# A change to a kernel

A Trainium2 kernel in raw Bass. Each change is traced through the code before it is run; then its result is given, and at the end why.

## The inputs

From the reference program:

~~~python
D_MODEL = 1024
BATCH = 1
SEQ = 256
DEPTH = 2
GRID_W = 64
CTX_LEN = 256
HEAD_DIM = 64
ATTN_SCALE = HEAD_DIM ** -0.5
BLOCK = 128
N_MIX_HEADS = D_MODEL // HEAD_DIM
A_HEADS = N_MIX_HEADS // 2
A_KV_HEADS = A_HEADS // 4
A_WINDOW = 128
B_HEADS = N_MIX_HEADS - A_HEADS
NA_KH_MAX = 8
NA_KW = 16
NA_QCOLS = 16
NA_KCOLS = 32
C_HEADS = D_MODEL // (2 * HEAD_DIM)
C_VDIM = 2 * HEAD_DIM
ROPE_THETA = 10000.0
ROPE_AXIS_DIM = HEAD_DIM // 2
FF_DIM = 256 * math.ceil(8 * D_MODEL / (3 * 256))
N_EXPERTS = 8
TOP_K = 2
EXPERT_FF = 7 * D_MODEL // 2
LN_EPS = 1e-5
N_EVEN = (DEPTH + 1) // 2
N_ODD = DEPTH // 2
DN_ALPHA = (2 * DEPTH) ** 0.25
DN_BETA = (8 * DEPTH) ** -0.25
MASK_VALUE = -1e30
A_Q = A_HEADS * HEAD_DIM
A_KV = A_KV_HEADS * HEAD_DIM
B_W = B_HEADS * HEAD_DIM
AB_SPLITS = [A_Q, A_Q + A_KV, A_Q + 2 * A_KV, A_Q + 2 * A_KV + B_W, A_Q + 2 * A_KV + 2 * B_W]
AB_IN = A_Q + 2 * A_KV + 3 * B_W
AB_OUT = A_Q + B_W
C_QK = C_HEADS * 2 * HEAD_DIM
~~~

The reference program's inputs, by name, type and shape:

~~~text
x: float32 [1, 256, 1024]
c: float32 [1, 1024]
ctx: float32 [1, 256, 1024]
c_ctx: float32 [1024]
w_mod: float32 [2, 1024, 6144]
b_mod: float32 [2, 6144]
ln_g: float32 [2, 2, 1024]
ln_b: float32 [2, 2, 1024]
w_in_ab: float32 [1, 1024, 2304]
w_out_ab: float32 [1, 1024, 1024]
sink_a: float32 [1, 8]
rpb_b: float32 [1, 8, 15, 31]
w_in_c: float32 [1, 1024, 3072]
w_out_c: float32 [1, 1024, 1024]
lam_c: float32 [1, 4, 64]
subln_c: float32 [1, 128]
w_ffn_up: float32 [1, 1024, 5632]
w_ffn_down: float32 [1, 2816, 1024]
w_router: float32 [1, 1024, 8]
w_exp_up: float32 [1, 8, 1024, 7168]
w_exp_down: float32 [1, 8, 3584, 1024]
~~~

## The kernel

This version passes the check below. Parts that the changes do not touch are left out, as marked.

~~~python
import math
from contextlib import ExitStack
import numpy as np
import concourse.bass as bass
from concourse import mybir
F32 = mybir.dt.float32
F32R = mybir.dt.float32r
U32 = mybir.dt.uint32
I32 = mybir.dt.int32
ALU = mybir.AluOpType
ACT = mybir.ActivationFunctionType
AX = mybir.AxisListType
P = 128
D = 1024
KT = D // P
SEQ = 256
CTX = 256
BLK = 4
TOK = BLK * P
DEPTH = 2
HD = 64
GRID_W = 64
# ... lines 23 to 27 left out
KH_MAX = 8
NKW = 16
# ... lines 30 to 35 stand in the diff
EPS = 1e-5
ALPHA = (2 * DEPTH) ** 0.25
SCALE = HD ** -0.5
MASK = -1e30 / SCALE
LAM_INIT = 0.8 - 0.6 * math.exp(-0.3)
# ... lines 41 to 47 stand in the diff
DR = 2 * ROWS - 1
DC = 2 * NKW - 1
ZL = 2 * GRID_W - 1
C_ID, C_ROT, C_MA, C_MB, C_COS, C_SIN, C_IOTA, C_ADD = 0, 128, 256, 768, 832, 1088, 1344, 1352
C_ALL = 1354
# ... lines 53 to 56 left out
NC = NE * PARTS
# ... lines 58 to 77 left out
    col = (np.arange(P) % GRID_W)[:, None]
# ... lines 79 to 82 left out
    half = HD // 2
# ... lines 84 to 115 left out
def trunk(nc, x, ctx_in, vecs, consts, item_consts, w_mod, ln_g, ln_b, w_in_ab, w_out_ab, sink_a, rpb, w_in_c,
          w_out_c, lam_c, subln, w_up, w_down, w_router, w_eup, w_edown, out):
    ctx = ExitStack()
    with ctx:
        base = 16512
        def sb(name, shape, dt, off):
            return nc.alloc_sbuf_tensor_at(name, shape, dt, offset=base + off)
        def sem(name):
            return ctx.enter_context(nc.semaphore(name))
        K = 1024
        X = sb("X", [P, BLK, D], F32, 0)
        HH = sb("HH", [P, KT, TOK], F32R, 16 * K)
        HL = sb("HL", [P, KT, TOK], F32R, 32 * K)
        ROWS_AT = sb("ROWS_AT", [P, KT, TOK], F32, 32 * K)
        RAW = sb("RAW", [P, RING, CW], F32, 48 * K)
        WH = sb("WH", [P, 2, CW], F32R, 80 * K)
        WL = sb("WL", [P, 2, CW], F32R, 96 * K)
        CN = sb("CN", [P, C_ALL], F32, 112 * K)
# ... lines 134 to 140 stand in the diff
        LAMP = sb("LAMP", [P, 4 * HD], F32, o); o += 1024
        SUBC = sb("SUBC", [P, 1], F32, o); o += 32
        SM = sb("SM", [P, 384], F32, o); o += 1536
        IDX = sb("IDX", [P, 8], U32, o); o += 32
        R0 = 125 * K
        assert o <= R0, o
        F = sb("F", [P, KT, TOK], F32, R0)
# ... lines 148 to 154 left out
        PT = sb("PT", [P, 2, 512], F32, R0 + 74 * K)
        PT0 = sb("PT0", [P, 4, 512], F32, R0 + 74 * K)
# ... lines 157 to 166 stand in the diff
        TMP = sb("TMP", [P, 512], F32, R0 + 80 * K)
        WR = sb("WR", [P, KT, NE], F32, R0 + 81 * K + 1024)
# ... lines 169 to 191 left out
        GATE3 = sb("GATE3", [P, D], F32, 16 * K)
        TMP3 = sb("TMP3", [P, 512], F32, 20 * K)
# ... lines 194 to 212 left out
        ACC = [sb(f"ACC{i}", [P, 512], F32, at) for i, at in enumerate((108 * K, 110 * K, R0 + 82624, o))]
# ... lines 214 to 216 left out
        SU = lambda g: SM[:, 32 + (g % 2) * 4:36 + (g % 2) * 4]
# ... lines 218 to 224 left out
        ST6 = SM[:, 96:144].rearrange("p (b s) -> p b s", b=4)
        MV = SM[:, 144:152].rearrange("p (b s) -> p b s", b=4)
        SV = SM[:, 152:156]
        SQ = SM[:, 156:160]
        RS = SM[:, 160:164]
        NMR = SM[:, 164:168]
# ... lines 231 to 242 left out
        PS = ctx.enter_context(nc.psum_tensor("PS", [P, 8, 512], F32))
        fbias = nc.dram_tensor("bias_rows", [B_HEADS * DR, GRID_W, ZL], F32, kind="Internal").ap()
        ident = CN[:, C_ID:C_ID + P]
        def mod_row(n):
            return ROWS_AT[:, n % 2 * 4:n % 2 * 4 + 4, TOK - P:TOK]
        chunks = []
# ... lines 249 to 253 left out
        for n0 in (0, 256, 512, 768, 1024, 1280, 1536):
# ... lines 255 to 257 left out
        C_OUT0 = len(chunks)
        for nh in range(2):
            for kh in range(2):
                move_chunk(w_out_ab[0], nh * 512, kh)
        C_UP = len(chunks)
        for st in range(FT // 2):
# ... lines 264 to 271 stand in the diff
            stat_chunk(wc, i * 256)
        for nh in range(2):
# ... lines 274 to 276 left out
        for nh in range(2):
            for kh in range(2):
                move_chunk(w_out_c[0], nh * 512, kh)
        C_MOE = len(chunks)
        loads = []
# ... lines 282 to 288 stand in the diff
        assert m_next == DEPTH * N_MOD
        pos = {("mod", m): m for m in range(2 * MOD_PRE)}
        pos.update({key: 2 * MOD_PRE + i for i, key in enumerate(loads)})
        def raw(kind, c):
            return RAW[:, pos[kind, c] % RING, :]
# ... lines 294 to 301 stand in the diff
        s_wr = sem("router_weights_landed")
# ... lines 303 to 305 left out
        s_modused = sem("mod_chunk_used")
# ... lines 307 to 312 stand in the diff
        s_modrow = sem("mod_row_copied")
        s_modcol = sem("mod_columns_in_psum")
        s_modc = sem("mod_columns_ready")
# ... lines 316 to 320 left out
        s_hps = sem("h_transposed")
        s_hf = sem("h_modulated")
        s_hr = sem("h_split")
# ... lines 324 to 326 left out
        s_rope = sem("rope_done")
# ... lines 328 to 346 left out
        s_gate = sem("gate_rows_ready")
        s_lnr = sem("norm_rows_landed")
        s_lnr3 = sem("last_norm_rows_landed")
        s_yps = sem("sublayer_out_in_psum")
        s_yread = sem("sublayer_out_read")
        s_var = sem("variance_ready")
        s_std = sem("deviation_ready")
        s_rs = sem("norm_scale_ready")
        s_xh = sem("normalised_block")
        s_ln = sem("norm_block_done")
        s_up = sem("up_in_psum")
        s_silg = sem("ffn_silu_done")
        s_mul = sem("ffn_product_done")
        s_gh = sem("ffn_hi_ready")
        s_gl = sem("ffn_lo_ready")
        s_dn = sem("ffn_down_chunk_done")
# ... lines 363 to 405 left out
        s_lame = sem("lambda_exp_done")
# ... lines 407 to 413 stand in the diff
        def n_keys(l, b):
            return CTX if l == 0 and b < 2 else TOK
# ... lines 416 to 419 left out
        def turn1_bank(q, half):
            return ((0, 1), (6, 7))[q][half]
        def osb1(q):
# ... lines 423 to 433 stand in the diff
            if g < 2:
# ... lines 435 to 477 left out
        used = []
        t, kh_n, y_n = 0, 0, 0
        for l in range(2):
# ... lines 481 to 484 left out
            for nh in range(2):
                kh_n += 1
                y_n += len(ln_blocks(2 * l))
# ... lines 488 to 494 stand in the diff
            slot = q % MRING
# ... lines 496 to 508 left out
        def count_load(eng):
            eng.wait_ge(s_tab, 1)
# ... lines 511 to 517 stand in the diff
                sp.dma_start(raw("mod", m), w_mod[l, nb, kh]).then_inc(landed("mod", m)[0], 16)
            for c in range(2 * MOD_PRE):
                if c >= RING:
                    sp.wait_ge(s_modused, c - RING + 1)
                load_mod(c)
            order_of = {v: k for k, v in pos.items()}
            for what, c in loads:
                before, cb = order_of[pos[what, c] - RING]
                sp.wait_ge(s_lo if before == "weight" else s_modused, cb + 1)
# ... lines 527 to 552 left out
        def _(gp):
# ... lines 554 to 579 left out
            for p in range(3):
# ... lines 581 to 584 left out
                gp.dma_start(LNR[:, 0, :], ln_g[p // 2, p % 2].partition_broadcast(P)).then_inc(s_lnr, 16)
                gp.dma_start(LNR[:, 1, :], ln_b[p // 2, p % 2].partition_broadcast(P)).then_inc(s_lnr, 16)
# ... lines 587 to 590 left out
        def _(pe):
            mm = nc.tensor.matmul
            def mm3(ps, ah, al, bh, bl, start, stop):
# ... lines 594 to 601 stand in the diff
                    at = (n % NB_MOD * 4 + j) * 2
                    last = mm(PS[:, bank, at:at + 2], mod_row(n)[:, j, :], CN[:, C_ADD:C_ADD + 2],
                              start=True, stop=True)
                return last
            def mod_half(n, kh, bank):
                pe.wait_ge(*landed("mod", 2 * n + kh))
                w = kview("m", raw("mod", 2 * n + kh))
                for k in range(4):
                    last = mm(PS[k * LANE:(k + 1) * LANE, bank, :], ST[:, kh * 4 + k, :], w[:, k, :],
                              start=(kh == 0), stop=(kh == 1))
                last.then_inc(s_modused, 1)
            def mod_rows(n0, n1, bank):
                for n in range(n0, n1):
                    if n - n0 >= 2:
                        pe.wait_ge(s_modrow, n - 1)
                    for kh in range(2):
                        mod_half(n, kh, n % 2)
# ... lines 619 to 628 stand in the diff
            def h_phase(h):
                bs = ln_blocks(h) if h == 3 else (0, 1, 2, 3)
                if h == 0:
                    pe.wait_ge(s_x, 64)
                    pe.wait_ge(s_modc, 1)
                else:
# ... lines 635 to 655 stand in the diff
                return c % 2
            def rope(l, i, tiles):
                for n, tt, j in rope_tiles(l, i):
                    pe.wait_ge(s_qdr, tiles)
                    if n >= 2:
                        pe.wait_ge(s_rope, n - 1)
                    mm(PS[:, 6 + n % 2, 0:SEQ], CN[:, C_ROT:C_ROT + P], tt[:, j, CTX:TOK],
                       start=True, stop=True).then_inc(s_rps, 1)
            def project(l):
# ... lines 665 to 672 left out
                def standing(w, cols, toks):
# ... lines 674 to 680 stand in the diff
                    return fill
                def plain(n0):
# ... lines 683 to 834 left out
                turn_block(1)
# ... lines 836 to 847 stand in the diff
                            tk = slice(b * P, (b + 1) * P)
# ... lines 849 to 852 left out
                            if kh == 1:
                                last.then_inc(s_yps, 1)
                        if kh == 0:
# ... lines 856 to 895 stand in the diff
                pe.wait_ge(s_wr, 16)
                pe.wait_ge(s_cm, 16)
                for i in range(2):
                    for k in range(KT):
                        last = mm(PS[:, i, 0:NE], F[:, k, (2 + i) * P:(3 + i) * P], WR[:, k, :],
# ... lines 901 to 932 left out
            def experts():
# ... lines 934 to 1095 left out
                pe.wait_ge(s_gev, n_it * KT + KT)
                pe.wait_ge(s_y, n_it * 10 + 10)
                gates(3)
                pe.wait_ge(s_gate, 12)
                scatter(0, 6)
                scatter(1, 7)
            h_phase(0)
# ... lines 1103 to 1113 stand in the diff
            h_phase(3)
# ... lines 1115 to 1117 left out
        def _(act):
            fn = nc.scalar.activation
            done = [0]
            def split(upto):
                for c in range(done[0], min(upto, C_MOE)):
# ... lines 1123 to 1129 stand in the diff
                fn(ST[:, :, s], VT[:, 96 + 8 * s:104 + 8 * s], ACT.Silu).then_inc(s_silu, 1)
            def mod_row_out(n, bank):
                act.wait_ge(s_modused, 2 * n + 2)
                fn(mod_row(n), PS[:, bank, :].rearrange("p (j q) -> p j q", j=4), ACT.Copy)\
                    .then_inc(s_modrow, 1)
            for n in range(MOD_PRE):
                mod_row_out(n, n % 2)
            act.wait_ge(s_lam, 1)
# ... lines 1138 to 1146 stand in the diff
                        last = fn(F[:, dt, lo:lo + 256], PS[:, dt % 4, lo:lo + 256], ACT.Identity,
                                  bias=MODC[:, l, seg * 8 + dt, s:s + 1],
                                  scale=MODC[:, l, (seg + 1) * 8 + dt, s:s + 1])
                    last.then_inc(s_hf, 1)
# ... lines 1151 to 1245 left out
            def gates(p):
                n = (0, 4, 8, 10)[p]
                for s in ((0, 1) if p < 2 else (1,)):
# ... lines 1249 to 1274 stand in the diff
                else:
# ... lines 1276 to 1287 stand in the diff
                for j in range(2):
                    act.wait_ge(s_up, 4 * st + j + 1)
                    if st >= 1:
                        act.wait_ge(s_mul, 2 * st - 1 + j)
# ... lines 1292 to 1312 stand in the diff
                act.wait_ge(s_gx, i + 1)
                fn(EV[:, 1:2], EV[:, 0:1], ACT.Exp).then_inc(s_ge, 1)
            act.wait_ge(*used[C_MOE - 1])
            def gathered(i, dt):
                act.wait_ge(s_gat, i * KT + (dt + 1))
                ps = PS[:, 7 if dt % 2 == 0 else 1, 0:SLOTS]
                shift, scale = MODC[:, 1, 24 + dt, 0:1], MODC[:, 1, 32 + dt, 0:1]
# ... lines 1320 to 1429 left out
        def _(dve):
# ... lines 1431 to 1435 left out
            def link(ins):
                ins.then_inc(chain_sem[0], 1)
                chain[0] += 1
                dve.wait_ge(chain_sem[0], term[0] + chain[0])
# ... lines 1440 to 1450 stand in the diff
            prod = SM[:, 240:368].rearrange("p (a c) -> p a c", a=2)
            link(v.tensor_tensor(prod, lp[:, :, 0, :], lp[:, :, 1, :], ALU.mult))
            v.reduce_sum(LT[:, 0:2], prod, AX.X).then_inc(s_lam, 1)
            link(v.tensor_scalar(SUBC[:, :], SUBC[:, :], 1.0 - LAM_INIT, None, ALU.mult))
            for l in range(DEPTH):
                for seg in (1, 4):
                    at = VT[:, l * 48 + seg * 8:l * 48 + seg * 8 + 8]
                    link(v.tensor_scalar(at, at, 1.0, None, ALU.add))
            mod_batches = [0]
            def mod_columns(n0, n1, bank):
                mod_batches[0] += 1
                dve.wait_ge(s_modcol, mod_batches[0])
                l, nb = divmod(n0, NB_MOD)
                nb, ne = nb * 4, (nb + n1 - n0) * 4
                ps = PS[:, bank, nb * 2:ne * 2].rearrange("p (n s) -> p n s", s=2)
                v.tensor_tensor(MODC[:, l, nb:ne, :], ps, VT[:, l * 48 + nb:l * 48 + ne].unsqueeze(2)
                                .to_broadcast([P, ne - nb, 2]), ALU.add).then_inc(s_modc, 1)
# ... lines 1468 to 1471 left out
            def mask_biases():
                dve.wait_ge(s_bl, 16 * ROWS * ROWS)
                for b in range(2):
# ... lines 1475 to 1497 stand in the diff
                dve.wait_ge(s_zero, 1)
                def front(gi, b, g):
                    nk = n_keys(0, b)
# ... lines 1501 to 1555 left out
                for i, (b, g) in enumerate(gs):
# ... lines 1557 to 1560 left out
                    if 1 <= i <= MOD_ATT:
                        n = MOD_PRE + i - 1
                        mod_columns(n, n + 1, 6)
# ... lines 1564 to 1569 stand in the diff
                    for j in range(4):
# ... lines 1571 to 1627 left out
                mean_squares(1)
# ... lines 1629 to 1657 stand in the diff
                dve.wait_ge(*((s_lnr3, 32) if p == 3 else (s_lnr, 32 * (p + 1))))
                for i, b in enumerate(bs):
                    xb = X[:, b, :]
                    dve.wait_ge(s_xh, ln_before[p] + i + 1)
# ... lines 1662 to 1676 stand in the diff
                if l == 0:
# ... lines 1678 to 1680 left out
                c0 = C_OUT0 if l == 0 else C_OUT1
# ... lines 1682 to 1716 stand in the diff
                link(v.tensor_copy(LG, PS[:, i, 0:NE]))
# ... lines 1718 to 1720 left out
                v.tensor_tensor(EV[:, 0:1], M8[:, 1:2], M8[:, 0:1], ALU.subtract).then_inc(s_gx, 1)
# ... lines 1722 to 1893 left out
def kernel(**inputs):
    import concourse.bacc as bacc
# ... lines 1896 to 1902 stand in the diff
    given["consts"] = shape_constants()
# ... lines 1904 to 1906 left out
    for name in INPUTS:
        a = given[name]
        arrays["in_" + name] = a
        args.append(nc.dram_tensor("in_" + name, a.shape, mybir.dt.from_np(a.dtype), kind="ExternalInput").ap())
    args.append(nc.dram_tensor("out_0", (1, SEQ, D), F32, kind="ExternalOutput").ap())
    trunk(nc, *args)
    return run_bass_kernel_spmd(nc, [arrays], core_ids=[0]).results[0]["out_0"]
~~~

## The check

Each version is built for the chip and then run in the instruction-level simulator with its race detector on. The run must end, and the outputs must be finite and agree with the reference within bounds. A version can fail by a data race, a semaphore race, a deadlock, NaN or inf, wrong values, a read of memory that it has not written, or a refusal by the build. The simulator fills memory that was never written with NaN and refuses most reads of bytes that still belong to an earlier tile.

## Change 1, to the kernel above

~~~diff
--- before.py
+++ after.py
@@ -30,6 +30,7 @@
 WINDOW = 128
 FF = 2816
 FT = FF // P
+DU = 1 + (FT - 2) // 4
 NE = 8
 EFF = 3584
 EFT = EFF // P
@@ -41,7 +42,7 @@
 CW = 2048
 NB_MOD = 6 * D // 512
 N_MOD = NB_MOD * 2
-MOD_PRE, MOD_ATT, MOD_GAP = 4, 13, (4, 3)
+MOD_PRE, MOD_ATT, MOD_DOWN = 4, 13, 6
 LANE = 32
 RING = 4
 MRING = 7
@@ -134,7 +135,7 @@
         o = 112 * K + 5440
         assert 4 * C_ALL <= 5440
         ZERO = sb("ZERO", [P, 512], F32, o); o += 2048
-        VT = sb("VT", [P, 112], F32, o); o += 448
+        VT = sb("VT", [P, 160], F32, o); o += 640
         ST = sb("ST", [P, KT, LANE], F32, o); o += 1024
         MODC = sb("MODC", [P, DEPTH, 48, 2], F32, o); o += 768
         SINK = sb("SINK", [P, A_HEADS], F32, o); o += 32
@@ -157,10 +158,11 @@
         OSB = sb("OSB", [P, D], F32, R0 + 78 * K)
         OSBX = sb("OSBX", [P, D], F32, R0 + 52 * K)
         VR = sb("VR", [112, P], F32, R0 + 62 * K)
+        VRN = sb("VRN", [48, P], F32, R0 + 62 * K + 512)
         ZP = sb("ZP", [B_HEADS * DR, ZL + 1], F32, R0 + 64 * K)
         GT = sb("GT", [P, FT, TOK], F32, R0)
-        GH = sb("GH", [P, 2, 2, TOK], F32R, R0 + 44 * K)
-        GL = sb("GL", [P, 2, 2, TOK], F32R, R0 + 52 * K)
+        GH = sb("GH", [P, 2, 4, TOK], F32R, R0 + 44 * K)
+        GL = sb("GL", [P, 2, 4, TOK], F32R, 16 * K)
         T = sb("T", [P, 2, 512], F32, R0 + 60 * K)
         GATE = sb("GATE", [P, 2, D], F32, R0 + 64 * K)
         LNR = sb("LNR", [P, 2, D], F32, R0 + 72 * K)
@@ -264,8 +266,10 @@
             stat_chunk(w_up[0], st * 256)
             stat_chunk(w_up[0], FF + st * 256)
         C_DN = len(chunks)
-        for j in range(FT // 2):
-            chunks.append(("d", w_down[0][j * 256:(j + 1) * 256, :].rearrange("(k p) n -> p k n", p=P)))
+        units = [(nh, u, 2 if u == 0 else 4, 0 if u == 0 else 4 * u - 2) for nh in range(2) for u in range(DU)]
+        for nh, u, nk, k0 in units:
+            rows = w_down[0][k0 * P:(k0 + nk) * P, nh * 512:(nh + 1) * 512]
+            chunks.append(("h" if u == 0 else "m", rows.rearrange("(k p) n -> p k n", p=P)))
         C_IN1 = len(chunks)
         wc = w_in_c[0]
         for i in range(8):
@@ -282,7 +286,7 @@
         m_next = 2 * MOD_PRE
         for c in range(C_MOE):
             loads.append(("weight", c))
-            rows_here = {C_OUT0: MOD_ATT, C_UP: MOD_GAP[0], C_IN1: MOD_GAP[1]}.get(c, 0)
+            rows_here = {C_OUT0: MOD_ATT, C_DN + DU + 2: 1}.get(c, int(C_DN <= c < C_DN + MOD_DOWN))
             for _ in range(2 * rows_here):
                 loads.append(("mod", m_next))
                 m_next += 1
@@ -294,8 +298,10 @@
         def landed(kind, c):
             return s_landed[pos[kind, c] % RING], 16 * (pos[kind, c] // RING + 1)
         def kview(kind, t):
-            k = {"s": 8, "m": 4, "d": 2}[kind]
-            return t.rearrange("p (k n) -> p k n", k=k)
+            k = {"s": 8, "m": 4, "h": 2}[kind]
+            return t[:, 0:CW // 2 if kind == "h" else CW].rearrange("p (k n) -> p k n", k=k)
+        def width(c):
+            return CW // 2 if chunks[c][0] == "h" else CW
         s_const = sem("constants_landed")
         s_x = sem("x_landed")
         s_small = sem("small_inputs_landed")
@@ -307,6 +313,7 @@
         s_hi = sem("weights_hi_ready")
         s_lo = sem("weights_lo_ready")
         s_khalf = sem("first_contraction_half_used")
+        s_fold = sem("norm_rows_folded")
         s_vt = sem("vectors_transposed")
         s_vtc = sem("vectors_copied")
         s_silu = sem("silu_c_ready")
@@ -407,7 +414,7 @@
         s_dve = sem("vector_chain")
         groups = [[(b, g) for b in range(4) for g in range(4)], [(b, g) for b in (2, 3) for g in range(4)]]
         NG0 = len(groups[0])
-        assert MOD_ATT <= NG0 - 3 and MOD_PRE + MOD_ATT + sum(MOD_GAP) == DEPTH * NB_MOD
+        assert MOD_ATT <= NG0 - 3 and MOD_PRE + MOD_ATT + MOD_DOWN + 1 == DEPTH * NB_MOD
         g_base = [0, NG0]
         pt_base = [0, 4 * NG0]
         NPT = 4 * NG0 + 2 * len(groups[1])
@@ -423,11 +430,22 @@
             return OSB if q == 0 else OSBX
         def ln_blocks(p):
             return (0, 1, 2, 3) if p < 2 else (2, 3)
+        h_before = [0, KT, 3 * KT, 5 * KT, 6 * KT]
         ln_before = [0, 4, 8, 10, 12]
         y_read = [0, 8, 16, 20]
         y_before = [0, 8, 8, 12]
         NT0 = 4 + 1 + 4 + 4 + 4 + 4
         NT1 = 8 + 8 + 8
+        def half_place(half, dt):
+            return (0, 4, 1, 5)[dt // 2] + 2 * half, dt % 2 * 2 * P
+        def gate_bank(p, s, half):
+            return (0 if p == 1 else 4) + s * 2 + half
+        def down_hi(i):
+            return GH[:, i % 2, :, :]
+        def down_lo(i):
+            return GH[:, 0, 2:4, :] if i == 0 else GL[:, i % 2, :, :]
+        def y_bank(p, nh, b):
+            return ((1 - nh) if p == 1 else nh) * 4 + b
         def head_of(l, g, j):
             if l == 1:
                 return 2 * g + j // 2, j % 2, 2 * g + j // 2
@@ -488,7 +506,7 @@
                 used += [(s_khalf, kh_n), (s_yps, y_n)]
             if l == 0:
                 used += [(s_up, 2 * i + 2) for i in range(FT)]
-                used += [(s_dn, j + 1 + (j == FT // 2 - 1)) for j in range(FT // 2)]
+                used += [(s_dn, nh * (DU + 3) + u + 1 + 3 * (u == DU - 1)) for nh, u, _, _ in units]
         assert len(used) == C_MOE and t == NT0 + NT1
         block = ctx.enter_context(nc.Block())
         def expert_raw(q):
@@ -511,7 +529,8 @@
             return eng.value_load(TAB[0:1, 0:1], min_val=2, max_val=NE)
         @block.sync
         def _(sp):
-            sp.dma_start(VR[:, :], vecs).then_inc(s_const, 16)
+            sp.dma_start(VR[:, :], vecs[0:112, :]).then_inc(s_const, 16)
+            sp.dma_start(VRN[:, :], vecs[112:160, :]).then_inc(s_const, 16)
             sp.dma_start(CN[:, :], consts).then_inc(s_const, 16)
             def load_mod(m):
                 l, nb, kh = m // N_MOD, m // 2 % NB_MOD, m % 2
@@ -594,8 +613,9 @@
                 mm(ps, ah, bh, start=start, stop=False)
                 mm(ps, ah, bl, start=False, stop=False)
                 return mm(ps, al, bh, start=False, stop=stop)
-            pe.wait_ge(s_const, 32)
-            nc.tensor.transpose(PS[:, 7, 0:112], VR[:, :], CN[0:112, C_ID:C_ID + 112]).then_inc(s_vt, 1)
+            pe.wait_ge(s_const, 48)
+            nc.tensor.transpose(PS[:, 7, 0:112], VR[:, :], CN[0:112, C_ID:C_ID + 112])
+            nc.tensor.transpose(PS[:, 7, 112:160], VRN[:, :], CN[0:48, C_ID:C_ID + 48]).then_inc(s_vt, 1)
             def mod_columns(n, bank):
                 pe.wait_ge(s_modrow, n + 1)
                 for j in range(4):
@@ -619,10 +639,6 @@
                     if n > n0:
                         mod_columns(n - 1, bank)
                 mod_columns(n1 - 1, bank).then_inc(s_modcol, 1)
-            def mod_gap(p):
-                pe.wait_ge(s_yread, 8 * p + 4)
-                n0 = MOD_PRE + MOD_ATT + sum(MOD_GAP[:p])
-                mod_rows(n0, n0 + MOD_GAP[p], 3)
             pe.wait_ge(s_silu, 2)
             pe.wait_ge(s_stz, 1)
             mod_rows(0, MOD_PRE, 2)
@@ -635,21 +651,31 @@
                     pe.wait_ge(s_ln, ln_before[h])
                 for dt in range(KT):
                     if dt >= 4:
-                        pe.wait_ge(s_hf, 8 * h + dt - 3)
-                    if dt == 3 and h in (1, 2):
-                        pe.wait_ge(s_modc, 1 + MOD_ATT + h)
+                        pe.wait_ge(s_hf, h_before[h] + dt - 3)
                     for b in bs:
                         last = nc.tensor.transpose(PS[:, dt % 4, b * P:(b + 1) * P],
                                                    X[:, b, dt * P:(dt + 1) * P], ident)
                     last.then_inc(s_hps, 1)
+            def h_halves(h):
+                for half in range(2):
+                    for j in range(2):
+                        b = 2 * half + j
+                        pe.wait_ge(s_xh, ln_before[h - 1] + b + 1)
+                        if j == 0:
+                            pe.wait_ge(s_yread, y_read[h - 1] + 4 + 2 * half + 2)
+                        for dt in range(KT):
+                            bank, at = half_place(half, dt)
+                            last = nc.tensor.transpose(PS[:, bank, at + j * P:at + (j + 1) * P],
+                                                       X[:, b, dt * P:(dt + 1) * P], ident)
+                            if j == 1:
+                                last.then_inc(s_hps, 1)
             def gates(p):
                 l, seg = p // 2, 2 if p % 2 == 0 else 5
                 for s, st in ((0, 1), (1, 0)) if l == 0 else ((1, 0),):
                     for half in range(2):
                         for j in range(4):
                             col = MODC[:, l, seg * 8 + half * 4 + j, st:st + 1].to_broadcast([P, P])
-                            last = mm(PS[:, 4 + s * 2 + half, j * P:(j + 1) * P], col, ident,
-                                      start=True, stop=True)
+                            last = nc.tensor.transpose(PS[:, gate_bank(p, s, half), j * P:(j + 1) * P], col, ident)
                         last.then_inc(s_gps, 1)
             def split_ready(c):
                 pe.wait_ge(s_lo, c + 1)
@@ -674,7 +700,10 @@
                     def fill(ps):
                         for k in range(KT):
                             if t[0] == t0:
-                                pe.wait_ge(s_hr, 16 * l + k + 1)
+                                if l == 0:
+                                    pe.wait_ge(s_hr, k + 1)
+                                elif k % 2 == 0:
+                                    pe.wait_ge(s_hr, 2 * KT + KT // 2 + k // 2 + 1)
                             last = mm3(ps, cols(WH, w, k), cols(WL, w, k), HH[:, k, toks], HL[:, k, toks],
                                        k == 0, k == KT - 1)
                         return last
@@ -836,12 +865,11 @@
             def project_out(l):
                 c = C_OUT0 if l == 0 else C_OUT1
                 pe.wait_ge(s_otr, 16 if l == 0 else 20)
+                pe.wait_ge(s_modc, 1 + MOD_ATT + 2 * l)
                 gates(2 * l)
                 for nh in range(2):
                     if nh == 1:
                         pe.wait_ge(s_gate, 4 if l == 0 else 10)
-                        if l == 0:
-                            pe.wait_ge(s_modc, 1 + MOD_ATT)
                     for kh in range(2):
                         w = split_ready(c)
                         for b in ln_blocks(2 * l):
@@ -856,40 +884,65 @@
                             last.then_inc(s_khalf, 1)
                         c += 1
             def ffn():
-                pe.wait_ge(s_hf, 16)
-                gates(1)
                 c = C_UP
                 for st in range(FT // 2):
                     if st == 1:
-                        pe.wait_ge(s_gate, 8)
+                        pe.wait_ge(s_hf, h_before[2])
                     if st >= 2:
                         pe.wait_ge(s_mul, 2 * (st - 1))
                     for gu in range(2):
                         w = split_ready(c)
                         for j in range(2):
                             for k in range(KT):
-                                if (st, gu, j) == (0, 0, 0):
-                                    pe.wait_ge(s_hr, 8 + k + 1)
+                                if (st, gu, j) == (0, 0, 0) and k % 2 == 0:
+                                    pe.wait_ge(s_hr, KT + KT // 2 + k // 2 + 1)
+                                    if k == 0:
+                                        pe.wait_ge(s_hf, h_before[1] + KT)
                                 last = mm3(PS[:, st % 2 * 4 + gu * 2 + j, :],
                                            kview("s", WH[:, w, :])[:, k, j * P:(j + 1) * P],
                                            kview("s", WL[:, w, :])[:, k, j * P:(j + 1) * P],
                                            HH[:, k, :], HL[:, k, :], k == 0, k == KT - 1)
                             last.then_inc(s_up, 1)
                         c += 1
-                pe.wait_ge(s_mul, FT)
-                for j in range(FT // 2):
+                pe.wait_ge(s_mul, FT - 2)
+                for i, (nh, u, nk, k0) in enumerate(units):
                     w = split_ready(c)
-                    pe.wait_ge(s_gl, j + 1)
-                    for nh in range(2):
-                        for b in range(BLK):
-                            tk = slice(b * P, (b + 1) * P)
-                            for k in range(2):
-                                last = mm3(PS[:, nh * 4 + b, :], GH[:, j % 2, k, tk], GL[:, j % 2, k, tk],
-                                           kview("d", WH[:, w, :])[:, k, nh * 512:(nh + 1) * 512],
-                                           kview("d", WL[:, w, :])[:, k, nh * 512:(nh + 1) * 512],
-                                           j == 0 and k == 0, j == FT // 2 - 1 and k == 1)
-                        if nh == 1 or j == FT // 2 - 1:
+                    pe.wait_ge(s_gl, i + 1)
+                    if i == DU:
+                        pe.wait_ge(s_gate, 8)
+                        pe.wait_ge(s_modc, 2 + MOD_ATT)
+                    kind = chunks[c][0]
+                    for b in range(BLK):
+                        tk = slice(b * P, (b + 1) * P)
+                        for k in range(nk):
+                            last = mm3(PS[:, y_bank(1, nh, b), :], down_hi(i)[:, k, tk], down_lo(i)[:, k, tk],
+                                       kview(kind, WH[:, w, :])[:, k, :], kview(kind, WL[:, w, :])[:, k, :],
+                                       u == 0 and k == 0, u == DU - 1 and k == nk - 1)
+                        if u == DU - 1:
                             last.then_inc(s_dn, 1)
+                    if u < DU - 1:
+                        last.then_inc(s_dn, 1)
+                    if i == 0:
+                        pe.wait_ge(s_mul, FT)
+                        gates(1)
+                        pe.wait_ge(s_gate, 8)
+                    if i < MOD_DOWN:
+                        n = MOD_PRE + MOD_ATT + i
+                        if i >= 2:
+                            pe.wait_ge(s_modrow, n - 1)
+                        for kh in range(2):
+                            mod_half(n, kh, n % 2)
+                        if i >= 1:
+                            mod_columns(n - 1, 2)
+                        if i == MOD_DOWN - 1:
+                            mod_columns(n, 2).then_inc(s_modcol, 1)
+                    if i == DU + 2:
+                        n = DEPTH * NB_MOD - 1
+                        pe.wait_ge(s_yread, y_read[1] + 2)
+                        for kh in range(2):
+                            mod_half(n, kh, 4)
+                    if i == DU + 3:
+                        mod_columns(n, 5).then_inc(s_modcol, 1)
                     c += 1
             def router():
                 pe.wait_ge(s_hf, 32)
@@ -1103,11 +1156,9 @@
             project(0)
             attention0()
             project_out(0)
-            mod_gap(0)
-            h_phase(1)
+            h_halves(1)
             ffn()
-            mod_gap(1)
-            h_phase(2)
+            h_halves(2)
             project(1)
             attention1()
             project_out(1)
@@ -1123,7 +1174,7 @@
                     act.wait_ge(*landed("weight", c))
                     if c >= 2:
                         act.wait_ge(*used[c - 2])
-                    fn(WH[:, c % 2, :], raw("weight", c), ACT.Copy).then_inc(s_hi, 1)
+                    fn(WH[:, c % 2, 0:width(c)], raw("weight", c)[:, 0:width(c)], ACT.Copy).then_inc(s_hi, 1)
                     done[0] = c + 1
             act.wait_ge(s_vtc, 1)
             for s in range(2):
@@ -1138,9 +1189,9 @@
             fn(LT[:, 2:4], LT[:, 0:2], ACT.Exp).then_inc(s_lame, 1)
             def h_phase(h):
                 l, seg = h // 2, 3 * (h % 2)
-                act.wait_ge(s_modc, {0: 1, 1: 1 + MOD_ATT, 2: 1 + MOD_ATT, 3: 3 + MOD_ATT}[h])
+                act.wait_ge(s_modc, 1 if h == 0 else 3 + MOD_ATT)
                 for dt in range(KT):
-                    act.wait_ge(s_hps, 8 * h + dt + 1)
+                    act.wait_ge(s_hps, h_before[h] + dt + 1)
                     for s, lo in ((1, 0), (0, CTX)):
                         if h == 3 and s == 1:
                             continue
@@ -1249,26 +1300,46 @@
                     for half in range(2):
                         act.wait_ge(s_gps, n + 1)
                         dst = GATE3 if p == 3 else GATE[:, s, :]
-                        fn(dst[:, half * 512:(half + 1) * 512], PS[:, 4 + s * 2 + half, :], ACT.Copy)\
+                        fn(dst[:, half * 512:(half + 1) * 512], PS[:, gate_bank(p, s, half), :], ACT.Copy)\
                             .then_inc(s_gate, 1)
                         n += 1
+            def root_table():
+                fn(SM[:, 247:248], CN[:, C_IOTA:C_IOTA + 1], ACT.Sqrt)
+            def norm_halves(p):
+                h = p + 1
+                l, seg = h // 2, 3 * (h % 2)
+                act.wait_ge(s_fold, 1)
+                def block(b):
+                    act.wait_ge(s_var, 4 * p + b + 1)
+                    fn(SQ[:, b:b + 1], SV[:, b:b + 1], ACT.Sqrt).then_inc(s_std, 1)
+                    act.wait_ge(s_rs, 4 * p + b + 1)
+                    fn(X[:, b, :], X[:, b, :], ACT.Identity, bias=NMR[:, b:b + 1], scale=RS[:, b:b + 1])\
+                        .then_inc(s_xh, 1)
+                def modulate(half, dts):
+                    for dt in dts:
+                        act.wait_ge(s_hps, h_before[h] + half * KT + dt // 2 * 2 + 2)
+                        bank, at = half_place(half, dt)
+                        fn(F[:, dt, half * CTX:(half + 1) * CTX], PS[:, bank, at:at + CTX], ACT.Identity,
+                           bias=MODC[:, l, seg * 8 + dt, 1 - half:2 - half],
+                           scale=MODC[:, l, (seg + 1) * 8 + dt, 1 - half:2 - half]).then_inc(s_hf, 1)
+                block(0)
+                block(1)
+                block(2)
+                modulate(0, range(0, 4))
+                block(3)
+                modulate(0, range(4, KT))
+                modulate(1, range(KT))
             def norm(p):
-                if p < 2:
-                    n0 = MOD_PRE + MOD_ATT + sum(MOD_GAP[:p])
-                    for n in range(n0, n0 + MOD_GAP[p] - 1):
-                        mod_row_out(n, n % 2)
-                act.wait_ge(s_var, p + 1)
+                act.wait_ge(s_var, 6 + p + 1)
                 n = len(ln_blocks(p))
                 fn(SQ[:, 0:n], SV[:, 0:n], ACT.Sqrt).then_inc(s_std, 1)
-                act.wait_ge(s_rs, p + 1)
+                act.wait_ge(s_rs, 6 + p + 1)
                 for i, b in enumerate(ln_blocks(p)):
                     fn(X[:, b, :], X[:, b, :], ACT.Identity, bias=NMR[:, i:i + 1], scale=RS[:, i:i + 1])\
                         .then_inc(s_xh, 1)
-                if p < 2:
-                    n0 += MOD_GAP[p] - 1
-                    mod_row_out(n0, n0 % 2)
             def mixer(l):
-                h_phase(2 * l)
+                if l == 0:
+                    h_phase(0)
                 project(l)
                 if l == 0:
                     attention0()
@@ -1276,12 +1347,20 @@
                     attention1()
                 gates(2 * l)
                 c0 = C_OUT0 if l == 0 else C_OUT1
+                if l == 0:
+                    root_table()
                 split(c0 + 5)
-                norm(2 * l)
+                if l == 1:
+                    norm(2)
             split(2)
             mixer(0)
-            h_phase(1)
-            gates(1)
+            norm_halves(0)
+            def product_hi(i):
+                nh, u, nk, k0 = units[i]
+                if i >= 2:
+                    act.wait_ge(*used[C_DN + i - 2])
+                act.wait_ge(s_mul, min(k0 + nk, FT))
+                fn(down_hi(i)[:, 0:nk, :], GT[:, k0:k0 + nk, :], ACT.Copy).then_inc(s_gh, 1)
             for st in range(FT // 2):
                 cg = C_UP + 2 * st
                 split(cg + 2)
@@ -1292,21 +1371,23 @@
                     fn(T[:, j, :], PS[:, st % 2 * 4 + j, :], ACT.Silu).then_inc(s_silg, 1)
                     if j == 0:
                         split(cg + 3)
-                if st < FT // 2 - 1:
-                    split(cg + 4)
-            split(C_DN + 2)
-            def product_hi(j):
-                if j >= 2:
-                    act.wait_ge(s_dn, j - 1)
-                act.wait_ge(s_mul, 2 * j + 2)
-                fn(GH[:, j % 2, :, :], GT[:, 2 * j:2 * j + 2, :], ACT.Copy).then_inc(s_gh, 1)
-            product_hi(0)
-            product_hi(1)
-            for j in range(FT // 2):
-                split(min(C_DN + j + 3, C_IN1 + 1))
-                if j + 2 < FT // 2:
-                    product_hi(j + 2)
-            norm(1)
+                split(cg + 4)
+                if st == 3:
+                    for i in range(2):
+                        product_hi(i)
+            for i in range(len(units)):
+                split(min(C_DN + i + 3, C_IN1 + 1))
+                if i == 0:
+                    gates(1)
+                if i < MOD_DOWN:
+                    n = MOD_PRE + MOD_ATT + i
+                    mod_row_out(n, n % 2)
+                if i == DU + 2:
+                    mod_row_out(DEPTH * NB_MOD - 1, 4)
+                if i + 2 < len(units):
+                    product_hi(i + 2)
+            root_table()
+            norm_halves(1)
             mixer(1)
             h_phase(3)
             for i in range(2):
@@ -1440,11 +1521,12 @@
             def split(upto):
                 for c in range(done[0], min(upto, C_MOE)):
                     dve.wait_ge(s_hi, c + 1)
-                    v.tensor_tensor(WL[:, c % 2, :], raw("weight", c), WH[:, c % 2, :].bitcast(F32),
+                    n = width(c)
+                    v.tensor_tensor(WL[:, c % 2, 0:n], raw("weight", c)[:, 0:n], WH[:, c % 2, 0:n].bitcast(F32),
                                     ALU.subtract).then_inc(s_lo, 1)
                     done[0] = c + 1
             dve.wait_ge(s_vt, 1)
-            v.tensor_copy(VT[:, :], PS[:, 7, 0:112]).then_inc(s_vtc, 1)
+            v.tensor_copy(VT[:, :], PS[:, 7, 0:160]).then_inc(s_vtc, 1)
             dve.wait_ge(s_vtc, 1)
             dve.wait_ge(s_small, 48)
             lp = LAMP[:, :].rearrange("p (a b c) -> p a b c", a=2, b=2)
@@ -1475,23 +1557,46 @@
                     rows = BIAS[:, b, :, :].rearrange("p h (r c) -> p (h r) c", r=ROWS)
                     mask = CN[:, C_MB:C_MB + GRID_W].unsqueeze(1).to_broadcast([P, B_HEADS * ROWS, GRID_W])
                     link(v.scalar_tensor_tensor(rows, rows, 1.0 / SCALE, mask, ALU.mult, ALU.add))
+            def fold(l, seg, j):
+                g, b = (VT[:, 112 + 8 * (2 * j + r):120 + 8 * (2 * j + r)].unsqueeze(2).to_broadcast([P, KT, 2])
+                        for r in range(2))
+                shift, scale = (MODC[:, l, 8 * (seg + r):8 * (seg + r + 1), :] for r in range(2))
+                tmp = SM[:, 368:384].rearrange("p (k s) -> p k s", s=2)
+                link(v.tensor_tensor(tmp, scale, b, ALU.mult))
+                link(v.tensor_tensor(shift, shift, tmp, ALU.add))
+                return v.tensor_tensor(scale, scale, g, ALU.mult)
+            def h_halves(h):
+                for half in range(2):
+                    toks = slice(half * CTX, (half + 1) * CTX)
+                    for k in range(0, KT, 2):
+                        dve.wait_ge(s_hf, h_before[h] + half * KT + k + 2)
+                        link(v.tensor_copy(HH[:, k:k + 2, toks], F[:, k:k + 2, toks]))
+                        v.tensor_tensor(HL[:, k:k + 2, toks], F[:, k:k + 2, toks],
+                                        HH[:, k:k + 2, toks].bitcast(F32), ALU.subtract).then_inc(s_hr, 1)
+            def spread(p, b):
+                xb = X[:, b, :]
+                dve.wait_ge(s_lnr, 32 * (p + 1))
+                dve.wait_ge(s_hps, h_before[p + 2])
+                link(v.tensor_tensor(xb, xb, LNR[:, 0, :], ALU.mult))
+                v.tensor_tensor(xb, xb, LNR[:, 1, :], ALU.add).then_inc(s_ln, 1)
             def h_phase(h):
                 toks = slice(0, TOK)
                 for dt in range(KT):
-                    dve.wait_ge(s_hf, 8 * h + dt + 1)
+                    dve.wait_ge(s_hf, h_before[h] + dt + 1)
                     link(v.tensor_copy(HH[:, dt, toks], F[:, dt, toks]))
                     v.tensor_tensor(HL[:, dt, toks], F[:, dt, toks], HH[:, dt, toks].bitcast(F32),
                                     ALU.subtract).then_inc(s_hr, 1)
             def rope(l, i):
                 cos, sin = CN[:, C_COS:C_COS + SEQ], CN[:, C_SIN:C_SIN + SEQ]
+                turned = OSB if l == 0 else OSBX
                 for n, tt, j in rope_tiles(l, i):
                     t = tt[:, j, CTX:TOK]
                     dve.wait_ge(s_rps, n + 1)
                     if n >= 1:
                         dve.wait_ge(s_rope, n)
-                    link(v.tensor_tensor(OSB[:, 0:SEQ], PS[:, 6 + n % 2, 0:SEQ], sin, ALU.mult))
+                    link(v.tensor_tensor(turned[:, 0:SEQ], PS[:, 6 + n % 2, 0:SEQ], sin, ALU.mult))
                     link(v.tensor_tensor(t, t, cos, ALU.mult))
-                    v.tensor_tensor(t, t, OSB[:, 0:SEQ], ALU.add).then_inc(s_rope, 1)
+                    v.tensor_tensor(t, t, turned[:, 0:SEQ], ALU.add).then_inc(s_rope, 1)
             def attention0():
                 gs = groups[0]
                 n_sink = [0]
@@ -1564,6 +1669,9 @@
                     if i + 1 < len(gs):
                         normalise(i + 1)
                 block_lo(NG0 - 1)
+                dve.wait_ge(s_modc, 1 + MOD_ATT)
+                fold(0, 3, 0)
+                fold(1, 0, 1).then_inc(s_fold, 1)
             def attention1():
                 def front(i):
                     gi = NG0 + i
@@ -1629,29 +1737,48 @@
                 block_scale(1)
                 block_lo(1)
             def residual(p, nh):
+                dve.wait_ge(s_gate, (4, 8, 10, 12)[p])
+                for b in ln_blocks(p):
+                    residual_block(p, nh, b)
+            def residual_block(p, nh, b):
                 bs = ln_blocks(p)
-                dve.wait_ge(s_gate, (4, 8, 10, 12)[p])
-                for i, b in enumerate(bs):
-                    half = slice(nh * 512, (nh + 1) * 512)
-                    if p == 1:
-                        dve.wait_ge(s_dn, FT // 2 + nh)
-                    elif p < 3:
-                        dve.wait_ge(s_yps, y_before[p] + nh * len(bs) + i + 1)
-                    y = ACC[i * 2 + nh][:, :] if p == 3 else PS[:, nh * 4 + b, :]
-                    gate = GATE3[:, half] if p == 3 else GATE[:, b // 2, half]
-                    tmp = TMP3 if p == 3 else TMP
-                    link(v.tensor_tensor(tmp[:, :], y, gate, ALU.mult))
-                    v.scalar_tensor_tensor(X[:, b, half], X[:, b, half], ALPHA, tmp[:, :],
-                                           ALU.mult, ALU.add).then_inc(s_yread, 1)
-                    dve.wait_ge(s_yread, y_read[p] + nh * len(bs) + i + 1)
-                    link(v.bn_stats(ST6[:, i, nh * 6:nh * 6 + 6], X[:, b, half]))
+                i = bs.index(b)
+                half = slice(nh * 512, (nh + 1) * 512)
+                if p == 1:
+                    dve.wait_ge(s_dn, nh * (DU + 3) + DU + b)
+                elif p < 3:
+                    dve.wait_ge(s_yps, y_before[p] + nh * len(bs) + i + 1)
+                y = ACC[i * 2 + nh][:, :] if p == 3 else PS[:, y_bank(p, nh, b), :]
+                gate = GATE3[:, half] if p == 3 else GATE[:, b // 2, half]
+                tmp = TMP3 if p == 3 else TMP
+                link(v.tensor_tensor(tmp[:, :], y, gate, ALU.mult))
+                v.scalar_tensor_tensor(X[:, b, half], X[:, b, half], ALPHA, tmp[:, :],
+                                       ALU.mult, ALU.add).then_inc(s_yread, 1)
+                dve.wait_ge(s_yread, y_read[p] + nh * len(bs) + i + 1)
+                link(v.bn_stats(ST6[:, i, nh * 6:nh * 6 + 6], X[:, b, half]))
+            def norm_halves(p):
+                def variance(b):
+                    link(v.bn_aggr(MV[:, b, :], ST6[:, b, :]))
+                    v.tensor_scalar(SV[:, b:b + 1], MV[:, b, 1:2], EPS, None, ALU.add).then_inc(s_var, 1)
+                def scale(b):
+                    dve.wait_ge(s_std, 4 * p + b + 1)
+                    link(v.reciprocal(RS[:, b:b + 1], SQ[:, b:b + 1]))
+                    v.scalar_tensor_tensor(NMR[:, b:b + 1], MV[:, b, 0:1], -1.0, RS[:, b:b + 1], ALU.mult, ALU.mult)\
+                        .then_inc(s_rs, 1)
+                for b in range(BLK):
+                    residual_block(p, 1, b)
+                    if b >= 1:
+                        scale(b - 1)
+                    variance(b)
+                scale(BLK - 1)
+                h_halves(p + 1)
             def norm(p):
                 bs = ln_blocks(p)
                 for i, b in enumerate(bs):
                     link(v.bn_aggr(MV[:, i, :], ST6[:, i, :]))
                 n = len(bs)
                 v.tensor_scalar(SV[:, 0:n], MV[:, 0:n, 1], EPS, None, ALU.add).then_inc(s_var, 1)
-                dve.wait_ge(s_std, p + 1)
+                dve.wait_ge(s_std, 6 + p + 1)
                 link(v.reciprocal(RS[:, 0:n], SQ[:, 0:n]))
                 v.scalar_tensor_tensor(NMR[:, 0:n], MV[:, 0:n, 0], -1.0, RS[:, 0:n], ALU.mult, ALU.mult)\
                     .then_inc(s_rs, 1)
@@ -1662,15 +1789,15 @@
                     rows = LNR3 if p == 3 else LNR
                     link(v.tensor_tensor(xb, xb, rows[:, 0, :], ALU.mult))
                     v.tensor_tensor(xb, xb, rows[:, 1, :], ALU.add).then_inc(s_ln, 1)
-                if p < 2:
-                    n0 = MOD_PRE + MOD_ATT + sum(MOD_GAP[:p])
-                    mod_columns(n0, n0 + MOD_GAP[p], 3)
             def mixer(l):
-                h_phase(2 * l)
+                if l == 0:
+                    h_phase(0)
                 for i, (c, _) in enumerate(projection(l)):
                     split(c + 2)
                     if i >= 1:
                         rope(l, i - 1)
+                    if l == 1 and 2 <= i < 2 + BLK:
+                        spread(1, i - 2)
                     if l == 0 and i == 5:
                         mask_biases()
                 dve.wait_ge(s_rope, N_ROPE0 if l == 0 else N_ROPE)
@@ -1682,35 +1809,50 @@
                 split(c0 + 4)
                 residual(2 * l, 0)
                 split(c0 + 5)
-                residual(2 * l, 1)
-                norm(2 * l)
+                if l == 0:
+                    norm_halves(0)
+                else:
+                    residual(2, 1)
+                    norm(2)
+            def product_lo(i):
+                nh, u, nk, k0 = units[i]
+                dve.wait_ge(s_gh, i + 1)
+                if i == 1:
+                    dve.wait_ge(s_up, 2 * FT)
+                v.tensor_tensor(down_lo(i)[:, 0:nk, :], GT[:, k0:k0 + nk, :], down_hi(i)[:, 0:nk, :].bitcast(F32),
+                                ALU.subtract).then_inc(s_gl, 1)
             split(2)
             mixer(0)
-            h_phase(1)
             for st in range(FT // 2):
                 cg = C_UP + 2 * st
                 split(cg + 3)
                 for j in range(2):
-                    if j == 1 and st < FT // 2 - 1:
+                    if j == 1:
                         split(cg + 4)
                     dve.wait_ge(s_silg, 2 * st + j + 1)
                     dve.wait_ge(s_up, 4 * st + 3 + j)
                     v.tensor_tensor(GT[:, 2 * st + j, :], T[:, j, :], PS[:, st % 2 * 4 + 2 + j, :],
                                     ALU.mult).then_inc(s_mul, 1)
-            split(C_DN + 2)
-            def product_lo(j):
-                dve.wait_ge(s_gh, j + 1)
-                v.tensor_tensor(GL[:, j % 2, :, :], GT[:, 2 * j:2 * j + 2, :], GH[:, j % 2, :, :].bitcast(F32),
-                                ALU.subtract).then_inc(s_gl, 1)
-            product_lo(0)
+                if 1 <= st <= BLK:
+                    spread(0, st - 1)
+                if st == 5:
+                    dve.wait_ge(s_mul, 2 * st + 2)
+                    product_lo(0)
             product_lo(1)
-            for j in range(FT // 2):
-                split(min(C_DN + j + 3, C_IN1 + 1))
-                if j + 2 < FT // 2:
-                    product_lo(j + 2)
-            residual(1, 0)
-            residual(1, 1)
-            norm(1)
+            for i in range(len(units)):
+                split(min(C_DN + i + 3, C_IN1 + 1))
+                if i + 2 < len(units):
+                    product_lo(i + 2)
+                if i == MOD_DOWN - 2:
+                    n = MOD_PRE + MOD_ATT
+                    mod_columns(n, n + MOD_DOWN, 2)
+                if i == DU:
+                    dve.wait_ge(s_ln, 4)
+                    residual(1, 0)
+                if i == DU + 3:
+                    n = DEPTH * NB_MOD - 1
+                    mod_columns(n, n + 1, 5)
+            norm_halves(1)
             mixer(1)
             for i in range(2):
                 dve.wait_ge(s_lg, i + 1)
@@ -1896,7 +2038,9 @@
     from concourse.bass_utils import run_bass_kernel_spmd
     given = {k: np.ascontiguousarray(v) for k, v in inputs.items()}
     given["vecs"] = np.concatenate([given["b_mod"].reshape(-1, P), given["c"].reshape(-1, P),
-                                    given["c_ctx"].reshape(-1, P)], axis=0)
+                                    given["c_ctx"].reshape(-1, P)]
+                                   + [given[n][l, j].reshape(-1, P) for l, j in ((0, 0), (0, 1), (1, 0))
+                                      for n in ("ln_g", "ln_b")], axis=0)
     given["w_mod"] = in_chunks(given["w_mod"].reshape(DEPTH, 2, 4, P, NB_MOD, 512), (0, 4, 1, 3, 2, 5))
     given["w_exp_up"] = in_chunks(given["w_exp_up"].reshape(NE, 2, 4, P, 2, EFF // 512, 512), (0, 4, 5, 1, 3, 2, 6))
     given["w_exp_down"] = in_chunks(given["w_exp_down"].reshape(NE, EFF // 512, 4, P, 2, 512), (0, 4, 1, 3, 2, 5))
~~~

### Trace

1. Hunks in order.
- `DU = 1 + (22-2)//4 = 6`. `MOD_DOWN = 6` replaces `MOD_GAP`.
- VT grows to 160 columns, and VRN is new at R0+62K+512. GH becomes [P,2,4,TOK]; GL moves to 16K, over HH.
- Down weights become 12 chunks: 6 units for each `nh`, with nk = 2,4,4,4,4,4. Kind "h" is half width.
- Load order: two mod chunks follow each of weights C_DN..C_DN+5, and two follow C_DN+8.
- New s_fold. Helpers `half_place`, `gate_bank`, `down_hi/lo`, `y_bank`; `used` follows s_dn.
- SP: vecs arrive in two DMAs, so s_const reaches 48.
- PE: second transpose into bank 7; `h_halves`; `gates` by transpose; `ffn` rewritten with gates and mod rows inside the down loop.
- ACT: `width`, `root_table`, `norm_halves`, and a down loop holding `split`, `gates(1)`, `mod_row_out` and `product_hi`.
- DVE: `fold`, `h_halves`, `spread`, `norm_halves`, `product_lo`, `mod_columns` in the down loop, and rope through OSBX in layer 1.
- Host: vecs gets 48 more rows.

2. Space below R0: 5440+2048+640+1024+768+32+1024+32+1536+32 = 12576 bytes past 112K, and R0 is 13312 past it. `assert o <= R0` holds. GH fills R0+44K..60K, and T starts at 60K. VR and VRN take 512 bytes each from 62K, below ZP at 64K. Closed.

3. Vectors: 96+8+8+48 = 160 rows. VRN rows 0..47 land in PS columns 112..159 of bank 7, and `pe.wait_ge(s_const, 48)` covers all three DMAs. `fold(0,3,0)` reads VT 112.. and 120.., the (0,0) gain and bias; `fold(1,0,1)` reads 128.. and 136... Shift becomes shift + scale·b and scale becomes scale·g, the correct algebra. The segments need mod rows 6..9 and 12..15. Rows 0..16 are ready at `dve.wait_ge(s_modc, 1 + MOD_ATT)`. Closed.

4. Does GL overwrite HH while the up matmuls read it? Unit 0's low part sits in `GH[:, 0, 2:4, :]`, outside HH. The first GL write is `product_lo(1)`, after `dve.wait_ge(s_up, 2 * FT)` = 44, and PE makes 11·4 = 44 increments. Closed.

5. PSUM in `h_halves(1)`. Half 0 uses banks 0,4,1,5 and waits for s_yread 6, when both output halves of blocks 0 and 1 have been read. Half 1 uses 2,6,3,7 and waits for 8. In `h_halves(2)` the waits are 14 and 16 with `y_bank` swapped, over the same bank set. Does the write of HH and HL that follows the F write overtake the output projection's operands? s_hps comes from transposes queued behind those matmuls, and the Trainium skill's TensorE page says that matmuls complete in program order. Closed.

6. PSUM in the down loop. Unit 0 writes banks 4..7, whose up values from st=9 were read by s_mul 20. `gates(1)` writes banks 0..3 after s_mul 22. Mod halves use banks 1,0,1,0,1,0 and the columns use bank 2. Unit 6 starts banks 0..3 after s_modc 15. Banks and counts agree.

7. Can the three queues and the ring move through the first down unit? Name the down weights W0.. and the mod chunks from m=34 as M34... The code is
`loads.append(("weight", c))` followed by `for _ in range(2 * rows_here)`.
With W0 at position a, the order is W0 a, M34 a+1, M35 a+2, W1 a+3, M36 a+4, M37 a+5, W2 a+6.
RING is 4, and SP does `before, cb = order_of[pos[what, c] - RING]` and then
`sp.wait_ge(s_lo if before == "weight" else s_modused, cb + 1)`.
W0 needs a-4, M34 needs a-3, M35 needs a-2 and W1 needs a-1. All of those are up weights, already split, so all four land. M36 needs W0 split, M37 needs M34 used, and W2 needs position a+2, which is M35: s_modused ≥ 36.

8. Who raises s_modused to 36? `mod_half(n, kh, n % 2)` increments it once for each half in order, so 36 is n=17, kh=1, at PE trip i=0. PE's order in that trip is the unit 0 matmuls, then
`if i == 0: pe.wait_ge(s_mul, FT)`, `gates(1)`, `pe.wait_ge(s_gate, 8)`,
and only then `if i < MOD_DOWN:` with its `mod_half` calls. So the increment to 36 stands behind s_gate 8.

9. Who raises s_gate to 8? ACT's `gates(0)` gives 4 and ACT's `gates(1)` gives 5..8. On ACT:
`for i in range(len(units)):` `split(min(C_DN + i + 3, C_IN1 + 1))` `if i == 0: gates(1)`.
At i=0 the split limit is C_DN+3. How far had ACT already split? The last up trip is st=10 with cg = C_UP+20, and `split(cg + 4)` reaches C_UP+24. C_DN = C_UP+22, so this is C_DN+2: W0 and W1 are done and W2 is not. So `split(C_DN+3)` performs `act.wait_ge(*landed("weight", c))` for W2 before `gates(1)` is issued.

10. Could something break the circle? ACT waits for W2 to land. SP issues W2 only at s_modused 36. PE gives 36 only after s_gate 8, and ACT gives 8 only after the W2 wait.
- Ring depth: W2 uses M35's slot exactly, and SP is in order behind its own wait.
- PE: one queue, and its s_gate wait is unconditional at i=0.
- DVE: at i=0 its `split` waits for s_hi of W2, so it stalls too; it supplies neither s_gate nor s_modused.
- The earlier `product_hi(0)` and `product_hi(1)` on ACT sit before the loop and do not touch s_gate.

Nothing releases it. The circle ACT → SP → PE → ACT is closed by program order alone and does not depend on timing.

11. Are the waits before it met, so that this point is reached? In the up loop, `product_hi(0)` and `product_hi(1)` at st=3 need s_mul 2 and 6. ACT has passed s_mul waits up to 2·3-1+1 = 6, so they pass. DVE's `product_lo(0)` at st=5 needs s_gh 1. `spread(0, ...)` at st=1..4 needs s_lnr 32 and s_hps h_before[2] = 24, both given by then (`h_halves(1)` makes 16 increments after the first 8). The mod rows of attention precede this part, in step with `MOD_ATT`. Unit 0 on PE needs s_gl 1 and s_lo of W0, both available.

12. Remaining places. DVE's `mod_columns` at i=4 waits for PE's trip i=5, which needs `product_lo(5)` from DVE trip 3 and W5 split from the same trip: no circle there. The last row, n=23, uses banks 4 and 5 after s_yread 10, when the first-half outputs of blocks 0 and 1 have been read. Other waits on s_const may sit in left-out lines; nothing rests on them.

13. Weighing. Layout, banks and arithmetic close. The fault met first, on every schedule, is at the start of the down projection: ACT's split of the third down weight is placed before `gates(1)`, while that weight's ring slot is freed only by a mod half behind PE's `wait_ge(s_gate, 8)`. The forecast is a deadlock.

Verdict before the run: it deadlocks (chance of passing: 4 in 100).

### Result

The version deadlocked.

~~~text
DeadlockException: Deadlock detected!
simulate(): machine quiescent with 17 timeline(s) still parked — deadlock:
  core 0 I-11877: parked on SemWait { wait: SyncWait { sync_type: semaphore, id: 117, ant_name: Some("weights_hi_ready"), wait_mode: sem_ge_imm, wait_value: Some(38), wait_reg: None }, receive_overhead_ns: 7 }
  core 0 I-1829: parked on SemWait { wait: SyncWait { sync_type: semaphore, id: 153, ant_name: Some("attention_split"), wait_mode: sem_ge_imm, wait_value: Some(20), wait_reg: None }, receive_overhead_ns: 8 }
  core 0 I-270: parked on SemWait { wait: SyncWait { sync_type: semaphore, id: 116, ant_name: Some("mod_chunk_used"), wait_mode: sem_ge_imm, wait_value: Some(35), wait_reg: None }, receive_overhead_ns: 0 }
[cut]
~~~

## Trying a fix

Steps 7 to 10 found it. `weights_hi_ready` 38 is DVE's wait for W2, likely chunk 37; `mod_chunk_used` 35 is SP stopped at M37, ahead of W2. `attention_split` 20 is likely downstream; the message is cut. `gates(1)` must precede ACT's W2 split.

~~~diff
--- before.py
+++ after.py
@@ -1377,7 +1377,7 @@
                         product_hi(i)
             for i in range(len(units)):
-                split(min(C_DN + i + 3, C_IN1 + 1))
                 if i == 0:
                     gates(1)
+                split(min(C_DN + i + 3, C_IN1 + 1))
                 if i < MOD_DOWN:
                     n = MOD_PRE + MOD_ATT + i
~~~

Unit 0 needs only W0, so PE reaches its gates, ACT raises `s_gate` to 8, and both halves of row 17 raise `s_modused` to 36. SP can then issue M37 and W2. Later trips need only mod halves used one trip earlier or in the same trip, without a fresh ACT wait. The risk is a fault in layer 1 that the deadlock hid, such as the reordered `spread` or an unseen buffer overlap. Chance of passing: 72 in 100.

The patched version failed with a data race.

~~~text
PsumBankConflict: PSUM bank conflict (core 0): PE WRITE(PS) and the earlier Activation READ(PS) both use PSUM bank 0, partitions 0-31, and nothing orders them: the earlier instruction is Activation instruction #478 and engine PE is only synchronized with Activation instructions through #477. Two engines may not access one 2048-byte PSUM bank within the same 32-partition quadrant at the same time, reads included and whether or not their bytes overlap (here partitions 0-127 on Activation and 0-127 on PE): the bank is one single-ported RAM per partition and the hardware does not arbitrate. On trn2 the NEFF runs to completion and NRT reports TRAINIUM_NC_ERROR_TYPE_PSUM_COLLISION (NRT_EXEC_COMPLETED_WITH_ERR, code 1004), a colliding read can return corrupted data and a colliding Activation or DVE write is mostly dropped; measured for every pairing of a PE write, an Activation read or write and a DVE read or write in one block, clean across quadrants and across banks. Order the two with a semaphore wait, or put them on different banks. (neuron-cc's scheduler fences such pairs, in a pass co
~~~

### A second try, on top of the first

The first deadlock is gone and a fault that it hid now shows. PE writes bank 0 while Activation #478 may still read it; PE is synchronized only through #477. `router()` waits for `s_hf` 32, the old total 4·8. The change made the total 8+16+16+8 = 48, as `h_before` lists, so 32 is reached inside the second `norm_halves`. In `h_phase(3)` PE's last wait, at dt=7, is 40+4 = 44, Activation's read at dt=3. Its next read, dt=4, uses bank 0, and `router()` starts `PS[:, i, 0:NE]` there with i=0, reading `F` tiles not yet written as well. The wait must cover all eight modulated tiles: `h_before[4]`. The other printed `s_hf`, `s_hps`, `s_hr`, `s_var` and `s_std` counts already follow the new totals. The message is cut after this pair.

~~~diff
--- before.py
+++ after.py
@@ -946,5 +946,5 @@
                     c += 1
             def router():
-                pe.wait_ge(s_hf, 32)
+                pe.wait_ge(s_hf, h_before[4])
                 pe.wait_ge(s_wr, 16)
                 pe.wait_ge(s_cm, 16)
~~~

`h_before[4]` is 48, exactly what Activation reaches after `h_phase(3)`: 8 increments, then 16, 16 and 8. The router then starts after every read of banks 0 to 3 and every write of `F`. Activation needs nothing from the router to finish `h_phase(3)`, so no circle forms. The risk is another stale total in left-out expert lines or a later overlap; layer 1 ran up to this point without a reported fault. Chance of passing: 83 in 100.

The patched version passed the check.

The last run confirms both mends together: `gates(1)` before ACT's split lets the down loop run, and the router wait raised to 48 orders PE behind ACT's last tiles. The patched version was not run on a chip. The patch cures both faults, adds no order beyond what the circle and the router's reads of `F` need, and gives up no part of the change. The printed code shows no further place to mend.

## Why change 1 failed

The deciding rule comes from the code: each engine's program waits in order, and SP's ring wait follows load order, so the signal that frees a slot may not stand behind a wait for the load that takes that slot, or for any load that SP issues after it. Before the change `MOD_GAP` put no mod chunk between down weights, ACT ran `gates(1)` ahead of the FFN's loops, and PE waited for `s_gate` 8 at the second up trip. A chip would hang too: no increment on the circle depends on timing.

The second fault has its own rule. Where every increment is 1, as on `s_hf`, a wait for at least a count covers a producer's work only if the count is no lower than the running total after that work. `router()` kept the total of four phases of `KT` increments, which was exact before the change. The change made the two middle phases 2·`KT` each. The Trainium skill's PSUM page says that TensorE writing a bank × quadrant while ScalarE reads it raises an error on a chip, and the colliding read can return wrong data.

The trace in hindsight. The forecast of a deadlock was right. Steps 7 to 10 decided it and hold. Step 10's "SP issues W2 only at s_modused 36" holds, but SP parks earlier, at 35 for M37, as step 7's order already gives. The result settles the reach question of step 11: the run got to W2. Step 12 missed an open place, `pe.wait_ge(s_hf, 32)` in `router`, while `h_before[4]` is 48 and PE's `h_phase(3)` waits only up to 44. The run after the first try met it as a PSUM bank conflict, and the patched version waits for `h_before[4]`. For the same reason step 13's "Layout, banks and arithmetic close" is false. Step 12 names left-out lines for other s_const waits; step 11's remark on the mod rows of attention rests on left-out lines too.

To carry over. When loads of two kinds share one in-order ring, and a use of one kind is put behind another engine's signal, check that this engine issues the signal before it waits for any load that SP can issue only after that use. A wait for a load that is issued without that use does no harm, as ACT's split of W1 ahead of `gates(1)` shows. When counts are renumbered through a table such as `h_before`, look for literal waits left at the old total.
